# A change to a kernel

A Trainium2 kernel in raw Bass. Each change is traced through the code before it is run; then its result is given, and at the end why.

## The inputs

From the reference program:

~~~python
D_MODEL = 1024
BATCH = 1
SEQ = 128
DEPTH = 2
DEC_BATCH = 1
DEC_SEQ = 512
PAST_LEN = 128
GRID_W = 64
HEAD_DIM = 64
MIX_WIDTH = D_MODEL
GROUP_WIDTH = MIX_WIDTH // 4
N_HEADS_A = GROUP_WIDTH // HEAD_DIM
KV_HEADS_A = 2
Q_PER_KV = N_HEADS_A // KV_HEADS_A
N_HEADS_C = GROUP_WIDTH // HEAD_DIM
N_FOURIER_GROUPS = GROUP_WIDTH // HEAD_DIM
FOURIER_GROUP_DIM = HEAD_DIM
SHORT_CONV = 3
DELTA_CHUNK = 64
Q_BLOCK = 128
ROPE_THETA = 10000.0
D_FF = 2816
N_MOD = 9
EPS = 1e-6
SPLIT_SIZES = (N_HEADS_A * HEAD_DIM, KV_HEADS_A * HEAD_DIM, KV_HEADS_A * HEAD_DIM,
               GROUP_WIDTH, GROUP_WIDTH, GROUP_WIDTH,
               GROUP_WIDTH, GROUP_WIDTH, GROUP_WIDTH, GROUP_WIDTH,
               N_HEADS_C, N_HEADS_C, N_HEADS_C, N_HEADS_C,
               GROUP_WIDTH)
PROJ_WIDTH = sum(SPLIT_SIZES)
kernel_name = 'hybrid_diffusion_parallel_groups_step'
~~~

The reference program's inputs, by name, type and shape:

~~~text
x_prompt: float32 [1, 128, 1024]
x_sample: float32 [1, 512, 1024]
c: float32 [1, 1024]
cache_k: float32 [1, 2, 2, 128, 64]
cache_v: float32 [1, 2, 2, 128, 64]
state_delta: float32 [1, 2, 2, 4, 64, 64]
c_ctx: float32 [1024]
mod_w: float32 [2, 1024, 9216]
mod_b: float32 [2, 9216]
norm_ffn1: float32 [2, 1024]
norm_mix: float32 [2, 1024]
norm_ffn2: float32 [2, 1024]
ffn1_w1: float32 [2, 1024, 2816]
ffn1_w3: float32 [2, 1024, 2816]
ffn1_w2: float32 [2, 2816, 1024]
ffn2_w1: float32 [2, 1024, 2816]
ffn2_w3: float32 [2, 1024, 2816]
ffn2_w2: float32 [2, 2816, 1024]
w_in: float32 [2, 1024, 2576]
w_out: float32 [2, 1024, 1024]
q_norm: float32 [2, 64]
k_norm: float32 [2, 64]
conv_b_w: float32 [2, 3, 256]
conv_c_w: float32 [2, 3, 768]
delta_a_log: float32 [2, 2, 4]
delta_dt_bias: float32 [2, 2, 4]
delta_norm: float32 [2, 64]
final_norm: float32 [1024]
~~~

## The kernel

This version passes the check below. Parts that the changes do not touch are left out, as marked.

~~~python
from contextlib import ExitStack
import concourse.bass as bass
from concourse import mybir
F32 = mybir.dt.float32
F32R = mybir.dt.float32r
ALU = mybir.AluOpType
ACT = mybir.ActivationFunctionType
AX = mybir.AxisListType
P = 128
D = 1024
KC = D // P
DEPTH = 2
CTX, LAT = 128, 512
T = CTX + LAT
NT = T // P
# ... lines 16 to 21 left out
BLK = 256
# ... lines 23 to 27 left out
STREAMS = ((0, 0, CTX), (1, CTX, T))
HALVES = ((0, 320), (320, 640))
V_MODB, V_NORM, V_CONVB, V_CONVC, V_QN, V_KN, V_DN = 0, MODC, MODC + 24, MODC + 30, MODC + 48, MODC + 49, MODC + 50
V_ROWS = MODC + 51
C_QA, C_KA, C_VA, C_GB, C_GC, C_XB, C_QC, C_KC, C_VC, C_ZC, C_XD = 0, 2, 3, 4, 6, 8, 10, 12, 14, 16, 18
COL_ROWS = 2304
# ... lines 34 to 40 stand in the diff
T_ID, T_ONE, T_SC, T_SEL, T_HEAD = 0, 128, 256, 258, 272
T_MASK = T_HEAD
T_NEG = T_MASK + 2 * LEVELS * CELL
T_TRI = T_NEG + 256
T_SUM = T_TRI + 256
T_BC = T_SUM + 98
# ... lines 47 to 64 left out
    def __init__(self, sem, per_layer, credit=0):
        self.sem, self.per_layer, self.credit = sem, per_layer, credit
    def at(self, layer, n):
        return layer * self.per_layer + (n + self.credit)
def build(nc, a, tables, mixer_tables, outs):
    with ExitStack() as ctx:
# ... lines 71 to 73 left out
        def at(name, cols, dt=F32, offset=None):
            off = place[0] if offset is None else offset
            t = nc.alloc_sbuf_tensor_at(name, [P, cols], dt, offset=off)
            if offset is None:
                place[0] = off + (cols * 4 + 31) // 32 * 32
            made[name] = off
            return t
        xT = at("xT", KC * T)[:].rearrange("p (c t) -> p c t", c=KC)
        hh = at("hh", KC * T, F32R)[:].rearrange("p (c t) -> p c t", c=KC)
        hl = at("hl", KC * T, F32R)[:].rearrange("p (c t) -> p c t", c=KC)
# ... lines 84 to 86 left out
        PTt = at("PT", 21 * T)
        PT = PTt[:].rearrange("p (c t) -> p c t", c=21)
        pt0 = made["PT"]
        gh = at("gh", 4 * T, F32R, pt0)[:].rearrange("p (g t) -> p g t", g=4)
        gl = at("gl", 4 * T, F32R, pt0 + 4 * T * 4)[:].rearrange("p (g t) -> p g t", g=4)
# ... lines 92 to 105 left out
        def ar(name, off, cols):
            assert off + cols <= 12288
            return at(name, cols, F32, arena0 + 4 * off)[:]
        ub = ar("ub", 0, U_ALL)
        A0 = U_ALL
        sq7 = ar("sq7", A0, 7 * T).rearrange("p (c t) -> p c t", c=7)
        cv = ar("cv", A0 + 7 * T, 2 * T).rearrange("p (b t) -> p b t", b=2)
        rrow = cv
        xcs = at("xcs", 5 * 256, F32, made["hh"] + 4 * T * 4)[:].rearrange("p (t n) -> p t n", t=5)
        kall = ar("kall", A0 + 1280, T)
        vtok = ar("vtok", A0 + 1920, 6 * 128).rearrange("p (t n) -> p t n", t=6)
        pexp = ar("pexp", A0 + 2688, 2 * T).rearrange("p (b t) -> p b t", b=2)
        pTs = ar("pTs", A0 + 3968, T).rearrange("p (k n) -> p k n", k=5)
        qs = ar("qs", A0 + 4608, 256).rearrange("p (c t) -> p c t", c=2)
        ckr = ar("ckr", A0 + 4864, 128)
        kct = ar("kct", A0 + 4992, 128)
        rtmp = ar("rtmp", A0 + 5120, 512)
        def dn(name, off, d, cols):
            return ar(f"{name}{d}", d * 6144 + off, cols)
        dd = []
        for d in range(2):
# ... lines 127 to 139 stand in the diff
            return 6 + d
        def half(b):
            return slice(CELL * b, CELL * b + CELL)
        def delta_tiles(i):
            return (slice(0, P), slice(0, P)) if i == 0 else (slice(i * P, (i + 1) * P), slice((NT - i) * P, (NT - i + 1) * P))
        oC = PT[:, 0:2, :]
# ... lines 146 to 149 left out
        Sctx = PT[:, 2, 0:512].rearrange("p (d c n) -> p d c n", d=2, c=2)
        Slat = PT[:, 3, 0:512].rearrange("p (d c n) -> p d c n", d=2, c=2)
# ... lines 152 to 155 left out
        mraw = [PTt[:, 12 * T + 2048 * m:12 * T + 2048 * (m + 1)].rearrange("p (k n) -> p k n", k=KC) for m in range(2)]
        mrow = PTt[:, 12 * T + 4096:12 * T + 5120].rearrange("p (m n) -> p m n", m=2)
# ... lines 158 to 164 left out
        mask = lambda d, lv: tcol(T_MASK + (d * LEVELS + lv) * CELL, CELL)
# ... lines 166 to 168 left out
        def bank(b, n=512, at=0):
            return ps_all[:, b * 512 + at:b * 512 + at + n]
        def pair(q):
            return ps_all[:, q * 1024 + 192:q * 1024 + 832]
        def cells(b, at, n=1):
            v = ps_all[:, b * 512:(b + 2) * 512].rearrange("p (k x) -> p k x", k=2)[:, :, at:at + 128 * n]
            return v.rearrange("p k (j x) -> p j k x", j=n)
# ... lines 176 to 213 left out
        pv_used = ev("pv_used", 10)
        f1_done, f1_used, f2_done, f_hi, f_lo = (ev(n, 2) for n in ("f1_done", "f1_used", "f2_done", "f_hi", "f_lo"))
        e_rows, rows_ready, e_ln = ev("e_rows", 1), ev("rows_ready", 1), ev("e_ln", 1)
        sp_x = ev("sp_x", 1)
        gt_done, gt_used, gc_done, gc_ready, gexp_ready, gcol_ready = (ev(n, 1) for n in ("gt_done", "gt_used", "gc_done", "gc_ready", "gexp_ready", "gcol_ready"))
        gr_done, gr_used, kv_done, kv_used = ev("gr_done", 1), ev("gr_used", 1), ev("kv_done", 4), ev("kv_used", 4)
# ... lines 220 to 227 stand in the diff
        fin_x, fin_t, fin_e = S("fin_x"), S("fin_t"), S("fin_e")
        block = ctx.enter_context(nc.Block())
        xrow = PTt[:, 0:NT * D].rearrange("p (t n) -> p t n", t=NT)
        fin_row = PTt[:, NT * D:2 * NT * D].rearrange("p (t n) -> p t n", t=NT)
        def raw_view(s, c, kind):
            if kind == "heads":
# ... lines 234 to 246 left out
        def _(sp):
# ... lines 248 to 276 left out
            for l in range(DEPTH):
# ... lines 278 to 294 left out
                for j in range(4):
# ... lines 296 to 298 left out
                    cols = wout[:, j * BLK:(j + 1) * BLK]
                    sp.wait_ge(raw_free[s].sem, raw_free[s].at(l, use))
                    for c in range(2):
                        sp.dma_start(r[:, c, :], cols[0:256, :].rearrange("(g c q) n -> c g q n", g=2, c=2)[c]).then_inc(raw_full[s], 16)
                    sp.dma_start(r[:, 2:8, :], cols.rearrange("(k p) n -> p k n", p=P)[:, 2:8, :]).then_inc(raw_full[s], 16)
# ... lines 304 to 312 left out
        def _(pool):
# ... lines 314 to 316 left out
            pool.drain().then_inc(vec_zero, 1)
# ... lines 318 to 322 left out
            pool.drain().then_inc(vec_zero, 1)
            def sums(l, st):
                for c in range(1, KC - 1):
                    pool.wait_ge(sq_ready.sem, sq_ready.at(l, 8 * st + c + 1))
                    pool.tensor_tensor(ssum, sqr[:, 0, :] if c == 1 else ssum, sqr[:, c % 2, :], ALU.add).then_inc(sum_ready.sem, 1)
                    pool.drain()
# ... lines 329 to 355 left out
            for l in range(DEPTH):
# ... lines 357 to 385 left out
                pool.drain().then_inc(oz_ready.sem, 1)
# ... lines 387 to 392 left out
                def masked(i, lv):
                    for d in range(2):
                        b, e = dd[d], dv[d]
                        if lv == 1:
                            pool.wait_ge(e["lt"].sem, e["lt"].at(l, i + 1))
                        if lv < 2 and i:
                            pool.wait_ge(e["y"].sem, e["y"].at(l, LEVELS * (i - 1) + (5 if lv else 4)))
                        if lv == 2:
                            pool.wait_ge(e["tt"].sem, e["tt"].at(l, TT_TILE * i + 2))
                        if lv >= 3:
                            pool.wait_ge(e["y"].sem, e["y"].at(l, LEVELS * i + lv - 2))
                        pool.tensor_tensor(b["B0" if lv % 2 == 0 else "B1"], b["LT"][i % 2],
                                           mask(d, lv).rearrange("p (o n) -> p o n", o=1).to_broadcast([P, 4, CELL]),
                                           ALU.mult).then_inc(e["bm"].sem, 1)
                for i in range(NT):
                    for lv in (1, 0, 2, 3, 4, 5):
                        masked(i, lv)
                    if i == 1:
                        for d in range(2):
                            pool.wait_ge(dv[d]["ose"].sem, dv[d]["ose"].at(l, 1))
                        settle(pool)
                        for c in range(2):
                            for g in range(2):
                                pool.dma_start(outs[4][0, one, :, 2 * c + g].rearrange("o d k v -> (o k) d v"),
                                               Sctx[64 * g:64 * g + 64, :, c, 64 * g:64 * g + 64]).then_inc(st_out.sem, 16)
# ... lines 418 to 423 left out
        def _(pe):
            def fp32(out, lhsT, rhs, start=True, stop=True, loose=False):
                return pe.matmul(out, lhsT, rhs, start=start, stop=stop, skip_group_check=loose)
# ... lines 427 to 551 left out
            for l in range(DEPTH):
# ... lines 553 to 628 left out
                for n, c in enumerate((C_QA, C_QA + 1, C_KA)):
                    fp32(bank((2, 3, 6)[n]), tcol(T_ROT), PT[:, c, CTX:T]).then_inc(rot_done.sem, 1)
# ... lines 631 to 689 left out
                for k, (chunk) in enumerate((C_KC, C_KC + 1, C_VC, C_VC + 1)):
# ... lines 691 to 709 left out
                h2 = lambda b: bank(b, 256).rearrange("p (c t) -> p c t", c=2)
                def in_cells(b, at, lhsT, rhs):
                    for h, g in QUADS:
                        r = half(g)
                        mm = fp32(cell(b, at, h, r), lhsT[r, h, :], rhs(r, h))
                    return mm
                def broadcasts(i, d):
                    e, cols = dv[d], delta_tiles(i)[d]
                    if d == 1:
                        pe.wait_ge(dv[0]["lt"].sem, dv[0]["lt"].at(l, i + 1))
                    elif i:
                        for o in range(2):
                            pe.wait_ge(dv[o]["tt"].sem, dv[o]["tt"].at(l, TT_TILE * (i - 1) + 1))
                    for h in range(4):
                        r = 4 * d + h
                        fp32(bank(0, P, P * h), ident[0:8, r:r + 1].to_broadcast([8, P]), gcr[:, cols])
                    for c in range(2):
                        sel = tb[0:8, T_BC + 128 * (2 * d + c):T_BC + 128 * (2 * d + c) + 128]
                        fp32(bank(1, 128, 128 * c), sel, er[:, cols])
                        mm = fp32(bank(1, 128, 256 + 128 * c), sel, PS[0:8, cols])
                    mm.then_inc(e["bcast"].sem, 1)
                def grams(i, d):
                    b, e, cols = dd[d], dv[d], delta_tiles(i)[d]
                    pe.wait_ge(e["diff"].sem, e["diff"].at(l, i + 1))
                    pe.wait_ge(e["staged"].sem, e["staged"].at(l, i + 1))
                    for h in range(4):
                        g, c = 64 * (h % 2), h // 2
                        kT = PT[g:g + 64, C_KC + c, cols]
                        fp32(bank(h % 2, P, c * P), kT, PT[g:g + 64, C_QC + c, cols])
                        mm = fp32(bank(h % 2, P, 256 + c * P), kT, b["kbT"][g:g + 64, c, :])
                    mm.then_inc(e["gram"].sem, 1)
                def first_turn(i):
                    pe.wait_ge(dv[1]["lt"].sem, dv[1]["lt"].at(l, i + 1))
                    for d in range(2):
                        b, e = dd[d], dv[d]
                        pe.wait_ge(e["bm"].sem, e["bm"].at(l, LEVELS * i + 2))
                        mm = in_cells(0, 128 * d, b["B0"], lambda r, h: idc[r, :])
                    mm.then_inc(dv[1]["b1"].sem, 1)
                def levels(i):
                    for lv in range(1, LEVELS):
                        for d in range(2):
# ... lines 751 to 762 stand in the diff
                            if lv == 1:
# ... lines 764 to 770 stand in the diff
                            pe.wait_ge(dv[d]["ose"].sem, dv[d]["ose"].at(l, i))
# ... lines 772 to 815 stand in the diff
                            for g in range(2):
                                fp32(h2(out_bank(d))[64 * g:64 * g + 64, c, :], b["vnew"][:, c, 64 * g:64 * g + 64], AQ[:, 2 * c + g, :],
                                     False, True, loose=True)
                        for c in range(2):
                            mm = fp32(bank(out_bank(d), 128, 256 + 128 * c), b["kdec"][:, c, :], b["vnew"][:, c, :])
                        mm.then_inc(e["os"].sem, 1)
                for d in range(2):
                    broadcasts(0, d)
                    grams(0, d)
# ... lines 825 to 832 stand in the diff
                    u = 4 + c
                    if start:
                        pe.wait_ge(split_full[u].sem, split_full[u].at(l, UN_MIX + 4))
                        pe.wait_ge(acc_used.sem, acc_used.at(l, ACC_OUT + c - 1))
                    return chunk_product(2 + c, u, [(k, k) for k in ks], rhs=h_rhs, start=start, stop=not start)
                head_norm_rows(1, 2)
# ... lines 839 to 865 left out
        def _(act):
            def hi_part(l, s, c, use, un_use, kind, extra=0):
# ... lines 868 to 870 left out
                act.copy(un_view(un[u][0], kind), raw_view(s, c, kind)).then_inc(hi_done[u].sem, 1)
# ... lines 872 to 886 left out
            def modulation(l, n):
                act.wait_ge(mod_free[1].sem, mod_free[1].at(l, 2 * n + 2))
                act.wait_ge(mcol_done.sem, mcol_done.at(l, n))
                act.copy(mrow, mod_rows).then_inc(mrow_ready.sem, 1)
            def feed_forward(l, f, ahead=None):
                ub_ = [0] * 6 if f == 0 else [un_ff2(u) for u in range(6)]
                rb_ = RAW_FF1 if f == 0 else RAW_FF2
                def hi_w13(i, c):
                    for s in range(2):
                        hi_part(l, s, c, rb_ + i, ub_[2 * s + c] + i, "cols", f * OUT_BLOCKS[s])
# ... lines 897 to 900 left out
                def chunk(i, c, more, q=0, mod=False):
# ... lines 902 to 907 left out
                    act.copy(gh[:, bass.ds(2 * (i % 2) + c, 1), :].rearrange("p o t -> p (o t)"), gf[:, c, :]).then_inc(gh_ready.sem, 1)
# ... lines 909 to 935 left out
            for n in range(0, 10, 2):
                act.wait_ge(xt_done, n + 1)
                t, q = n // 2, n % 2
                act.copy(xT[:, 4 * q:4 * q + 4, t * P:(t + 1) * P], bank(n % 4).rearrange("p (c t) -> p c t", c=4)).then_inc(xt_used, 1)
# ... lines 940 to 952 left out
            for l in range(DEPTH):
# ... lines 954 to 956 left out
                def evac(q, c, s, use):
                    u = 2 * s + c
                    act.wait_ge(unit_done[u].sem, unit_done[u].at(l, UN_MIX + use + 1))
                    act.copy(PT[:, bass.ds(q, 1), :].rearrange("p o t -> p (o t)"), pair(2 + c)).then_inc(acc_used.sem, 1)
# ... lines 961 to 971 left out
                act.copy(PS[0:64, :], pair(2)[0:64, :]).then_inc(acc_used.sem, 1)
                act.drain().then_inc(acc_used.sem, 1)
                act.drain().then_inc(proj_done.sem, 1)
                def fourier_features(c):
# ... lines 976 to 978 left out
                    act.copy(xcs, ps_all[:, 2816:4096].rearrange("p (t n) -> p t n", t=5)).then_inc(f1_used.sem, 1)
                def fourier_tokens(c):
                    act.wait_ge(f2_done.sem, f2_done.at(l, c + 1))
                    act.copy(hh[:, 6 + c, :].rearrange("p (t n) -> p t n", t=5), tiles5(4)).then_inc(f_hi.sem, 1)
                for n in range(3):
                    act.activation(sq7[:, n, :], PT[:, NORMS[n], :], ACT.Square)
                for n in range(6):
                    act.wait_ge(cv_ready.sem, cv_ready.at(l, n + 1))
                    act.activation(PT[:, C_QC + n, :], cv[:, n % 2, :], ACT.Silu).then_inc(cv_used.sem, 1)
                    if n < 4:
                        act.drain()
                        sq = act.activation(sq7[:, NORMS.index(C_QC + n), :], PT[:, C_QC + n, :], ACT.Square)
# ... lines 991 to 996 left out
                act.drain()
# ... lines 998 to 1002 left out
                act.copy(hh[:, 2:4, :], PT[:, C_GB:C_GB + 2, :]).then_inc(ob_hi.sem, 1)
                fourier_tokens(1)
                act.wait_ge(tr_done.sem, tr_done.at(l, 1))
                act.copy(vtok[:, 1:5, :], bank(0).rearrange("p (t n) -> p t n", t=4))
                act.copy(vtok[:, 5, :], bank(1, 128))
                act.copy(kct, bank(1, 128, 128))
                act.copy(kall[:, 0:P], bank(1, 128, 256)).then_inc(tr_used.sem, 1)
                def attend(n, latent, part="whole"):
                    w = T if latent else P
# ... lines 1012 to 1016 left out
                    def out(k):
                        act.wait_ge(pT_done.sem, pT_done.at(l, 4 * n + k + 1))
                        if latent:
                            act.copy(pTs, tiles5(4)).then_inc(pT_used.sem, 1)
                        else:
                            act.copy(pTs[:, 0, :], tiles5(4)[:, 0, :]).then_inc(pT_used.sem, 1)
# ... lines 1023 to 1044 left out
                act.drain()
                act.activation(PT[32:40, 9, :], PT[32:40, 9, :], ACT.Exp, scale=-1.0)
                act.drain()
                act.activation(PT[32:40, 9, :], PT[32:40, 9, :], ACT.Ln, bias=ones[32:40, 0:1]).then_inc(e_ln.sem, 1)
                for k in range(4):
                    act.wait_ge(kv_done.sem, kv_done.at(l, k + 1))
                    act.copy((ktok, vtokc)[k // 2][:, k % 2], tiles5((4, 6)[k % 2])).then_inc(kv_used.sem, 1)
# ... lines 1052 to 1056 left out
                act.copy(gcr.rearrange("p (t n) -> p t n", t=5), tiles5(2)[0:8])
                act.activation(er.rearrange("p (t n) -> p t n", t=5), tiles5(2)[0:8], ACT.Exp).then_inc(gr_used.sem, 1)
                def decay(i, d):
                    b, e = dd[d], dv[d]
                    act.wait_ge(e["diff"].sem, e["diff"].at(l, i + 1))
                    act.activation(b["E"], b["E"], ACT.Exp).then_inc(e["decay"].sem, 1)
                def levels(i):
                    for lv in range(1, LEVELS):
                        for d in range(2):
                            b, e = dd[d], dv[d]
                            act.wait_ge(e["y"].sem, e["y"].at(l, LEVELS * i + lv))
# ... lines 1068 to 1098 stand in the diff
                act.wait_ge(nr_done.sem, nr_done.at(l, 2))
                act.activation(PT[0:14, 9, :], pair(0)[0:14, :], ACT.Sqrt, bias=tb[0:14, T_SC + 1:T_SC + 2],
                               scale=1.0 / HEAD).then_inc(nq_ready.sem, 1)
                act.wait_ge(oc_gate.sem, oc_gate.at(l, 1))
                act.copy(hh[:, 4:6, :], oC).then_inc(oc_hi.sem, 1)
                for j in range(1, 4):
# ... lines 1105 to 1116 left out
        def _(ve):
            def lo_part(l, s, c, un_use, kind, frees):
                u = 2 * s + c
                ve.wait_ge(hi_done[u].sem, hi_done[u].at(l, un_use + 1))
                ve.tensor_tensor(un_view(un[u][1], kind), raw_view(s, c, kind), un_view(un[u][0], kind).bitcast(F32),
                                 ALU.subtract).then_inc(split_full[u].sem, 1)
                if frees:
                    ve.drain().then_inc(raw_free[s].sem, 1)
            def inverse_roots(l, st):
# ... lines 1126 to 1128 left out
                ve.drain()
# ... lines 1130 to 1135 left out
            def modulation_ready(l, st):
                gain = lcol[l][:, V_NORM + 8 * st:V_NORM + 8 * st + 8].rearrange("p (c o) -> p c o", o=1).to_broadcast([P, KC, 2])
                ve.scalar_tensor_tensor(mA[:, st], mods[l][:, 24 * st + 8:24 * st + 16, :], 1.0, gain, ALU.add, ALU.mult)
            def norm(l, st):
                def scaled(c):
                    for s, lo, hi in STREAMS:
                        i = ve.scalar_tensor_tensor(t1[:, c % 2, lo:hi], xT[:, c, lo:hi], mA[:, st, c, s:s + 1], ssum[:, lo:hi],
                                                    ALU.mult, ALU.mult)
# ... lines 1144 to 1146 left out
                for c in range(KC):
                    ve.wait_ge(hh_ready.sem, hh_ready.at(l, 8 * st + c + 1))
                    for s, lo, hi in STREAMS:
                        i = ve.scalar_tensor_tensor(hl[:, c, lo:hi], t1[:, c % 2, lo:hi], mods[l][:, 24 * st + c, s:s + 1],
                                                    hh[:, c, lo:hi].bitcast(F32), ALU.add, ALU.subtract)
                    i.then_inc(h_ready.sem, 1)
                    if c + 2 < KC:
                        ve.drain()
                        scaled(c + 2)
            def residual(l, o, q, gate_chunk):
                for s, lo, hi in STREAMS:
                    i = ve.scalar_tensor_tensor(xT[:, o, lo:hi], pair(q)[:, lo:hi], mods[l][:, gate_chunk + o, s:s + 1],
                                                xT[:, o, lo:hi], ALU.mult, ALU.add)
                i.then_inc(acc_used.sem, 1)
            def feed_forward(l, f, ahead=None):
                ub_ = [0] * 6 if f == 0 else [un_ff2(u) for u in range(6)]
                st = 0 if f == 0 else 2
                def lo_w13(i, c):
                    for s in range(2):
                        lo_part(l, s, c, ub_[2 * s + c] + i, "cols", c == 1)
# ... lines 1167 to 1169 left out
                def gated(i, c, q=1):
# ... lines 1171 to 1173 left out
                    ve.scalar_tensor_tensor(gf[:, c, :], pair(q), 0.5, sil[:, c, :], ALU.mult, ALU.mult).then_inc(gf_ready.sem, 1)
                def gated_lo(i, c):
# ... lines 1176 to 1178 left out
                    ve.tensor_tensor(gl[:, g, :].rearrange("p o t -> p (o t)"), gf[:, c, :],
                                     gh[:, g, :].rearrange("p o t -> p (o t)").bitcast(F32), ALU.subtract).then_inc(g_ready.sem, 1)
# ... lines 1181 to 1190 left out
                def step(i, more, mod=False):
# ... lines 1192 to 1198 left out
                    def between(o):
                        if o == 0 and mod:
                            modulation(ml, i + (first - 1))
                            ve.drain()
# ... lines 1203 to 1217 left out
                if f == 0 or l + 1 < DEPTH:
                    ve.drain()
                    modulation_ready(l + f, 1 - f)
                    ve.drain()
# ... lines 1222 to 1236 left out
            ve.drain().then_inc(x_ready, 1)
            for c in range(1, KC - 1):
                ve.wait_ge(sq_ready.sem, sq_ready.at(0, c + 1))
                ve.tensor_tensor(ssum, sqr[:, 0, :] if c == 1 else ssum, sqr[:, c % 2, :], ALU.add).then_inc(sum_ready.sem, 1)
                ve.drain()
# ... lines 1242 to 1247 left out
            ve.drain()
# ... lines 1249 to 1252 left out
            ve.drain()
            modulation_ready(0, 0)
            ve.drain()
            inverse_roots(0, 0)
            for l in range(DEPTH):
# ... lines 1258 to 1272 left out
                def conv(dst, src, w):
                    ve.tensor_scalar(dst, src, vcol[:, w(1):w(1) + 1], None, ALU.mult)
                    ve.drain()
                    for _, lo, hi in STREAMS:
                        ve.scalar_tensor_tensor(dst[:, lo + 1:hi], src[:, lo:hi - 1], vcol[:, w(0):w(0) + 1], dst[:, lo + 1:hi], ALU.mult, ALU.add)
                    ve.drain()
# ... lines 1279 to 1281 left out
                def fourier_lo(c):
                    ve.wait_ge(f_hi.sem, f_hi.at(l, c + 1))
                    ve.tensor_tensor(hl[:, 6 + c, :].rearrange("p (t n) -> p t n", t=5), tiles5(4),
                                     hh[:, 6 + c, :].rearrange("p (t n) -> p t n", t=5).bitcast(F32), ALU.subtract).then_inc(f_lo.sem, 1)
                for n in range(6):
                    if n >= 2:
                        ve.wait_ge(cv_used.sem, cv_used.at(l, n - 1))
                    conv(cv[:, n % 2, :], PT[:, C_QC + n, :], lambda j, n=n: V_CONVC + 6 * j + n).then_inc(cv_ready.sem, 1)
                for c in range(2):
# ... lines 1291 to 1293 left out
                    ve.drain()
                    conv(PT[:, C_GC + c, :], PT[:, C_XB + c, :], lambda j, c=c: V_CONVB + 2 * j + c)
                    ve.drain()
# ... lines 1297 to 1300 left out
                for n, c in enumerate(NORMS):
                    ve.wait_ge(bc_done.sem, bc_done.at(l, n + 1))
                    if n < 3:
                        v = V_QN if n < 2 else V_KN
                        i = ve.scalar_tensor_tensor(PT[:, c, :], PT[:, c, :], vcol[:, v:v + 1], pair(n % 2), ALU.mult, ALU.mult)
                    else:
                        i = ve.tensor_tensor(PT[:, c, :], PT[:, c, :], pair(n % 2), ALU.mult)
                    i.then_inc(bc_used.sem, 1)
                ve.wait_ge(ob_hi.sem, ob_hi.at(l, 1))
                ve.tensor_tensor(hl[:, 2:4, :], PT[:, C_GB:C_GB + 2, :], hh[:, 2:4, :].bitcast(F32), ALU.subtract)
                fourier_lo(1)
                ve.wait_ge(mt_in.sem, mt_in.at(l, 80))
                for n, c in enumerate((C_QA, C_QA + 1, C_KA)):
                    ve.wait_ge(rot_done.sem, rot_done.at(l, n + 1))
                    ve.tensor_tensor(rtmp, bank((2, 3, 6)[n]), ub[:, U_SIN:U_SIN + 512], ALU.mult)
                    ve.tensor_tensor(PT[:, c, CTX:T], PT[:, c, CTX:T], ub[:, U_COS:U_COS + 512], ALU.mult)
                    ve.drain()
                    i = ve.tensor_tensor(kall[:, CTX:T] if c == C_KA else PT[:, c, CTX:T], PT[:, c, CTX:T], rtmp, ALU.add)
                    ve.drain()
                ve.drain().then_inc(roped.sem, 1)
                def attend(n, t, latent, part="whole"):
                    w = T if latent else P
                    def queries(t):
                        ve.tensor_copy(qs, PT[:, C_QA:C_QA + 2, bass.ds(t * P, P)]).then_inc(qs_ready.sem, 1)
                    def peak(k, n=n):
                        j = 4 * (k % 2)
                        ve.wait_ge(s_done.sem, s_done.at(l, 4 * n + k + 1))
                        ve.tensor_reduce(ast[:, j:j + 1], pair(k % 2)[:, 0:w], AX.X, ALU.max)
                        ve.drain()
                        ve.tensor_scalar(ast[:, j + 1:j + 2], ast[:, j:j + 1], -HEAD ** -0.5, None, ALU.mult).then_inc(nmax_ready.sem, 1)
                    def scale(k):
# ... lines 1332 to 1334 left out
                        ve.drain()
                        ve.tensor_scalar(pexp[:, k % 2, 0:w], pexp[:, k % 2, 0:w], ast[:, j + 3:j + 4], None, ALU.mult).then_inc(p_ready.sem, 1)
                    def heads_out(c):
# ... lines 1338 to 1341 left out
                        ve.drain()
                        ve.tensor_tensor(hl[:, c, bass.ds(t * P, P)], o, hs.bitcast(F32), ALU.subtract).then_inc(pv_used.sem, 1)
# ... lines 1344 to 1368 left out
                ve.drain()
# ... lines 1370 to 1372 left out
                ve.drain()
                ve.tensor_scalar(PS[32:40, :], PS[32:40, :], adt[32:40, 2:3], -1.0, ALU.mult, ALU.mult).then_inc(rows_ready.sem, 1)
# ... lines 1375 to 1379 left out
                ve.drain()
                ve.tensor_tensor(gk(G_T), bank(1, 40, 40).rearrange("p (t e) -> p t e", t=NT), gk(G_GC), ALU.subtract)
                ve.drain()
                ve.tensor_scalar(gk(G_T), gk(G_T), 0.0, None, ALU.min).then_inc(gc_ready.sem, 1)
                ve.wait_ge(gexp_ready.sem, gexp_ready.at(l, 1))
                ve.tensor_tensor(gk(G_BG), gk(G_BETA), gk(G_EG), ALU.mult)
                ve.drain().then_inc(gcol_ready.sem, 1)
# ... lines 1387 to 1392 left out
                hx = lambda x: x.rearrange("p (k g) t -> p k (g t)", k=2)
                cg = lambda x: x.rearrange("p (c g) t -> p c g t", c=2)
                def tile(i, d):
                    return 0 if i == 0 else (i, NT - i)[d]
                def col(k, i, d, h, p0=0, p1=P):
                    at = 40 * k + 8 * tile(i, d) + 4 * d + h
                    return gsm[p0:p1, at:at + 1]
                def staging(i, d):
                    b, e, cols = dd[d], dv[d], delta_tiles(i)[d]
                    ve.wait_ge(e["bcast"].sem, e["bcast"].at(l, i + 1))
                    for h in range(4):
                        w = ve.scalar_tensor_tensor(b["E"][:, h, :], bank(0, P, P * h), col(G_GC, i, d, h), negm(d), ALU.subtract, ALU.min)
# ... lines 1405 to 1417 stand in the diff
                    r, o = half(d), half(1 - d)
                    ve.tensor_tensor(cg(b["X"][i % 2])[r], gram[r, 1, :, :, o], cg(b["E"])[r, :, :, o], ALU.mult).then_inc(e["lt"].sem, 1)
                def first_inverse(i):
                    for d in range(2):
                        b, e = dd[d], dv[d]
                        ve.wait_ge(dv[1]["b1"].sem, dv[1]["b1"].at(l, i + 1))
                        ve.tensor_tensor(b["TJ"][:, 0].rearrange("p (k g) t -> p k g t", k=2), id4.rearrange("p (k g) t -> p k g t", k=2),
                                         cells(0, 128 * d)[:, 0].rearrange("p k (g t) -> p k g t", g=2), ALU.subtract).then_inc(e["tt"].sem, 1)
                        ve.tensor_tensor(b["TJ"][:, 1], id4, b["B0"], ALU.subtract).then_inc(e["tt"].sem, 1)
                def scaled_keys(i):
                    for d in range(2):
                        b, e, t = dd[d], dv[d], tile(i, d)
                        for src, k, dst in ((ktok, G_BG, "kbg"), (vtokc, G_BETA, "vb"), (ktok, G_KD, "kdec")):
                            g = gk(k)[:, t, 4 * d:4 * d + 4].rearrange("p (c g u) -> p c g u", c=2, g=2)
                            w = ve.tensor_tensor(b[dst].rearrange("p c (g n) -> p c g n", g=2),
                                                 src[:, :, t, :].rearrange("p c (g n) -> p c g n", g=2),
                                                 g.to_broadcast([P, 2, 2, HEAD]), ALU.mult)
                        w.then_inc(e["kb"].sem, 1)
                def levels(i):
                    for lv in range(1, LEVELS):
                        for d in range(2):
                            b, e = dd[d], dv[d]
                            z = inverse_bank(d)
                            ve.wait_ge(e["p1"].sem, e["p1"].at(l, LEVELS * i + lv))
                            if lv < LEVELS - 1:
# ... lines 1443 to 1449 stand in the diff
                                                         b["TJ"][r, 1].rearrange("p (k g) t -> p k g t", k=2),
                                                         cells(z, 256)[r, 0].rearrange("p k (g t) -> p k g t", g=2), ALU.subtract)
# ... lines 1452 to 1457 stand in the diff
                        e, cols = dv[d], delta_tiles(i)[d]
                        ve.wait_ge(e["os"].sem, e["os"].at(l, i + 1))
                        ve.tensor_tensor(oC[:, :, cols], oC[:, :, cols], bank(out_bank(d), 256).rearrange("p (c t) -> p c t", c=2), ALU.add)
                        for c in range(2):
                            for g in range(2):
                                r = slice(64 * g, 64 * g + 64)
                                sv = St[r, d, c, r]
                                w = ve.scalar_tensor_tensor(sv, sv, col(G_EGL, i, d, 2 * c + g, 64 * g, 64 * g + 64),
                                                            bank(out_bank(d), 64, 256 + 128 * c + 64 * g)[r, :],
                                                            ALU.mult, ALU.add)
                        w.then_inc(e["ose"].sem, 1)
                        ve.drain()
# ... lines 1470 to 1481 stand in the diff
                ve.wait_ge(nq_ready.sem, nq_ready.at(l, 2))
                ve.reciprocal(PT[0:14, 8, :], PT[0:14, 9, :]).then_inc(nrow_ready.sem, 1)
                for c in range(2):
                    ve.wait_ge(bc_done.sem, bc_done.at(l, 8 + c))
                    ve.scalar_tensor_tensor(oC[:, c, :], oC[:, c, :], vcol[:, V_DN:V_DN + 1], pair(c % 2), ALU.mult, ALU.mult).then_inc(bc_used.sem, 1)
                ve.drain()
                ve.tensor_tensor(oC, oC, PT[:, C_ZC:C_ZC + 2, :], ALU.mult).then_inc(oc_gate.sem, 1)
                ve.wait_ge(oc_hi.sem, oc_hi.at(l, 1))
                ve.tensor_tensor(hl[:, 4:6, :], oC, hh[:, 4:6, :].bitcast(F32), ALU.subtract).then_inc(oc_lo.sem, 1)
                for j in range(1, 4):
                    s, use = (2, 0, 1, 2)[j], (3, 4, 4, 4)[j]
                    for c in range(2):
                        lo_part(l, s, c, UN_MIX + (use - 1 if 2 * s + c == 3 else use), "cols", c == 1)
# ... lines 1495 to 1500 left out
                ve.drain()
# ... lines 1502 to 1504 left out
            for c in range(KC):
                ve.scalar_tensor_tensor(xT[:, c, :], xT[:, c, :], fcol[:, c:c + 1], ssum, ALU.mult, ALU.mult).then_inc(fin_x, 1)
# ... lines 1507 to 1518 left out
def _tables():
# ... lines 1520 to 1525 left out
    for lv in range(LEVELS):
        n = 2 ** lv
        m = (((i // (2 * n)) == (j // (2 * n))) & (j // n % 2 == 0) & (i // n % 2 == 1))[0:CELL, 0:CELL]
        for d, v in enumerate((m, m.T)):
            at = T_MASK + (d * LEVELS + lv) * CELL
# ... lines 1531 to 1581 left out
def kernel(**inputs):
# ... lines 1583 to 1591 left out
    for name, value in zip(("tables", "mixer_tables"), _tables()):
        arrays[name] = value
        extra.append(nc.dram_tensor(name, value.shape, F32, kind="ExternalInput").ap())
# ... lines 1595 to 1598 left out
~~~

## The check

Each version is built for the chip and then run in the instruction-level simulator with its race detector on. The run must end, and the outputs must be finite and agree with the reference within bounds. A version can fail by a data race, a semaphore race, a deadlock, NaN or inf, wrong values, a read of memory that it has not written, or a refusal by the build. The simulator fills memory that was never written with NaN and refuses most reads of bytes that still belong to an earlier tile.

## Change 1, to the kernel above

~~~diff
--- before.py
+++ after.py
@@ -34,7 +34,7 @@
 COL_XD = 2320
 LEVELS = 6
 TT_TILE = LEVELS + 2
-YE_TILE = LEVELS + 1
+YE_TILE = LEVELS
 CELL = 64
 QUADS = ((0, 0), (2, 1), (1, 0), (3, 1), (2, 0), (0, 1), (3, 0), (1, 1))
 NORMS = (C_QA, C_QA + 1, C_KA, C_KC, C_KC + 1, C_QC, C_QC + 1)
@@ -127,13 +127,14 @@
             f4 = lambda n, o: dn(n, o, d, 512).rearrange("p (h t) -> p h t", h=4)
             f2 = lambda n, o: dn(n, o, d, 256).rearrange("p (c t) -> p c t", c=2)
             fc = lambda n, o: dn(n, o, d, 256).rearrange("p (h t) -> p h t", h=4)
-            spare = PTt[:, (C_VC, C_XD)[d] * T:(C_VC, C_XD)[d] * T + 512].rearrange("p (h t) -> p h t", h=4)
-            dd.append(dict(E=f4("dE", 0), AQ=(f4("dAQ", 512), spare), LT=(fc("dLTa", 1024), fc("dLTb", 1280)),
+            spare = PTt[:, (C_VC, C_XD)[d] * T:(C_VC, C_XD)[d] * T + 1280]
+            a3 = lambda n: spare[:, n:n + 512].rearrange("p (h t) -> p h t", h=4)
+            dd.append(dict(E=f4("dE", 0), AQ=(f4("dAQ", 512), a3(0), a3(512)), W=fc("dW", 3840), LT=(fc("dLTa", 1024), fc("dLTb", 1280)),
                            X=(fc("dXa", 1536), fc("dXb", 1792)), B0=fc("dB0", 2048), B1=fc("dB1", 2304), Y=fc("dY", 2560),
                            TJ=dn("dTJ", 2816, d, 512).rearrange("p (j h t) -> p j h t", j=2, h=4), TF=f4("dTF", 3328),
                            kbg=f2("dkbg", 4096), vb=f2("dvb", 4352),
                            kdec=f2("dkdec", 4608), nwT=f2("dnwT", 4864), vnew=f2("dvnew", 5120),
-                           qg=(f2("dqg", 5376), f2("dqh", 5888)), kbT=f2("dkbT", 5632)))
+                           qg=(f2("dqg", 5376), f2("dqh", 5888), spare[:, 1024:1280].rearrange("p (c t) -> p c t", c=2)), kbT=f2("dkbT", 5632)))
         def inverse_bank(d):
             return 2 + 2 * d
         def out_bank(d):
@@ -220,8 +221,8 @@
         oz_ready = ev("oz_ready", 1)
         dv = [dict((n, ev(f"{n}{d}", k * NT)) for n, k in (
             ("bcast", 1), ("diff", 1), ("decay", 1), ("staged", 1), ("gram", 1), ("lt", 1), ("bm", LEVELS), ("b1", 1), ("tt", TT_TILE),
-            ("y", LEVELS), ("ye", YE_TILE), ("p1", LEVELS), ("kb", 1),
-            ("wt", 1), ("wte", 1), ("vn", 1), ("vne", 1), ("os", 1), ("ose", 1))) for d in range(2)]
+            ("y", LEVELS), ("ye", YE_TILE), ("p1", LEVELS - 1), ("kb", 1),
+            ("wt", 2), ("wte", 2), ("vn", 1), ("vne", 1), ("os", 1), ("ose", 1))) for d in range(2)]
         st_out = ev("st_out", 16 * 4)
         oc_ready, oc_gate, oc_hi, oc_lo = ev("oc_ready", 1), ev("oc_gate", 1), ev("oc_hi", 1), ev("oc_lo", 1)
         kv_out = ev("kv_out", 32)
@@ -751,12 +752,8 @@
                             b, e = dd[d], dv[d]
                             pe.wait_ge(e["bm"].sem, e["bm"].at(l, LEVELS * i + lv + 1))
                             pe.wait_ge(e["tt"].sem, e["tt"].at(l, TT_TILE * i + (lv + 1 if lv > 1 else 1)))
-                            if lv == 1 and i:
-                                pe.wait_ge(e["vne"].sem, e["vne"].at(l, i))
                             in_cells(inverse_bank(d), 0, b["B0" if lv % 2 == 0 else "B1"],
                                      lambda r, h: b["TJ"][r, 0, h, :]).then_inc(e["y"].sem, 1)
-                        if i + 1 < NT and lv < 5:
-                            (broadcasts if lv % 2 else grams)(i + 1, lv // 3)
                         for d in range(2):
                             b, e = dd[d], dv[d]
                             pe.wait_ge(e["ye"].sem, e["ye"].at(l, YE_TILE * i + lv))
@@ -764,7 +761,11 @@
                                 pe.wait_ge(e["tt"].sem, e["tt"].at(l, TT_TILE * i + 2))
                             in_cells(inverse_bank(d), 128, b["TJ"][:, 1], lambda r, h: b["Y"][r, h, :])
                             in_cells(inverse_bank(d), 256, b["Y"], lambda r, h: b["TJ"][r, 1, h, :]).then_inc(e["p1"].sem, 1)
-                def join(i):
+                        if i + 1 < NT and lv < 5:
+                            (broadcasts if lv % 2 else grams)(i + 1, lv // 3)
+                        if i and lv < 5:
+                            (corner, keys_in, new_values, state_out)[lv - 1](i - 1)
+                def cross(i):
                     for d in range(2):
                         pe.wait_ge(dv[d]["tt"].sem, dv[d]["tt"].at(l, TT_TILE * i + TT_TILE - 1))
                         if i:
@@ -772,44 +773,44 @@
                     for h in range(4):
                         for d in range(2):
                             mm = fp32(bank(out_bank(d), CELL, 256 + CELL * h)[half(1 - d), :],
-                                      dd[d]["X"][i % 2][half(d), h, :], dd[d]["TJ"][half(d), 0, h, :])
+                                      dd[d]["X"][i % 2][half(d), h, :], dd[d]["W"][half(d), h, :])
                             if h == 3:
                                 mm.then_inc(dv[d]["y"].sem, 1)
+                def corner(i):
                     for d in range(2):
                         pe.wait_ge(dv[d]["tt"].sem, dv[d]["tt"].at(l, TT_TILE * i + TT_TILE))
                         pe.wait_ge(dv[d]["ye"].sem, dv[d]["ye"].at(l, YE_TILE * i + LEVELS))
                     for h in range(4):
                         for d in range(2):
                             mm = fp32(bank(out_bank(d), CELL, CELL * h)[half(d), :],
-                                      dd[d]["Y"][half(1 - d), h, :], dd[d]["TF"][half(1 - d), h, half(1 - d)])
+                                      dd[d]["W"][half(1 - d), h, :], dd[d]["TF"][half(1 - d), h, half(1 - d)])
                             if h == 3:
-                                mm.then_inc(dv[d]["p1"].sem, 1)
-                def state_step(i):
+                                mm.then_inc(dv[d]["wt"].sem, 1)
+                def keys_in(i):
+                    for d in range(2):
+                        b, e = dd[d], dv[d]
+                        pe.wait_ge(e["kb"].sem, e["kb"].at(l, i + 1))
+                        pe.wait_ge(e["wte"].sem, e["wte"].at(l, 2 * i + 1))
+                        for h in range(4):
+                            g, c = 64 * (h % 2), h // 2
+                            mm = fp32(h2(out_bank(d))[g:g + 64, c, :], b["kbg"][:, c, g:g + 64], b["TF"][:, h, :])
+                        mm.then_inc(e["wt"].sem, 1)
+                def new_values(i):
                     St = Slat if i else Sctx
                     for d in range(2):
                         b, e = dd[d], dv[d]
-                        pe.wait_ge(e["kb"].sem, e["kb"].at(l, i + 1))
-                        pe.wait_ge(e["ye"].sem, e["ye"].at(l, YE_TILE * i + YE_TILE))
-                        if i + 1 < NT:
-                            pe.wait_ge(dv[1]["lt"].sem, dv[1]["lt"].at(l, i + 2))
-                        for h in range(4):
-                            g, c = 64 * (h % 2), h // 2
-                            mm = fp32(h2(d)[g:g + 64, c, :], b["kbg"][:, c, g:g + 64], b["TF"][:, h, :])
-                        mm.then_inc(e["wt"].sem, 1)
+                        pe.wait_ge(e["wte"].sem, e["wte"].at(l, 2 * i + 2))
+                        for c in range(2):
+                            fp32(bank(out_bank(d), 128, 256 + 128 * c), b["nwT"][:, c, :], St[:, d, c, :])
+                            for g in range(2):
+                                mm = fp32(bank(out_bank(d), 64, 256 + 128 * c + 64 * g), b["TF"][:, 2 * c + g, :], b["vb"][:, c, 64 * g:64 * g + 64],
+                                          False, True, loose=True)
+                        mm.then_inc(e["vn"].sem, 1)
+                def state_out(i):
+                    St = Slat if i else Sctx
                     for d in range(2):
                         b, e = dd[d], dv[d]
-                        pe.wait_ge(e["wte"].sem, e["wte"].at(l, i + 1))
-                        for c in range(2):
-                            fp32(h2(inverse_bank(d))[:, c, :], b["nwT"][:, c, :], St[:, d, c, :])
-                            for g in range(2):
-                                mm = fp32(bank(inverse_bank(d), 64, 128 * c + 64 * g), b["TF"][:, 2 * c + g, :], b["vb"][:, c, 64 * g:64 * g + 64],
-                                          False, True, loose=True)
-                        mm.then_inc(e["vn"].sem, 1)
-                    if i + 1 < NT:
-                        first_turn(i + 1)
-                    for d in range(2):
-                        b, e = dd[d], dv[d]
-                        qg, AQ = b["qg"][i % 2], b["AQ"][i % 2]
+                        qg, AQ = b["qg"][i % 3], b["AQ"][i % 3]
                         pe.wait_ge(e["vne"].sem, e["vne"].at(l, i + 1))
                         for c in range(2):
                             fp32(h2(out_bank(d))[:, c, :], St[:, d, c, :], qg[:, c, :])
@@ -825,8 +826,13 @@
                 first_turn(0)
                 for i in range(NT):
                     levels(i)
-                    join(i)
-                    state_step(i)
+                    if i + 1 < NT:
+                        first_turn(i + 1)
+                    cross(i)
+                corner(NT - 1)
+                keys_in(NT - 1)
+                new_values(NT - 1)
+                state_out(NT - 1)
                 for d in range(2):
                     pe.wait_ge(dv[d]["ose"].sem, dv[d]["ose"].at(l, NT))
                 def first_out(c, ks, start):
@@ -1068,31 +1074,37 @@
                             act.copy(b["Y"].rearrange("p (k g) t -> p k (g t)", k=2), cells(inverse_bank(d), 0)[:, 0]).then_inc(e["ye"].sem, 1)
                         if i + 1 < NT and lv in (2, 4):
                             decay(i + 1, lv // 4)
-                def join(i):
-                    hc = lambda x: x.rearrange("p (h t) -> p h t", h=4)
+                        if i and lv < 4:
+                            (corner, keys_in, new_values)[lv - 1](i - 1)
+                hc = lambda x: x.rearrange("p (h t) -> p h t", h=4)
+                def cross(i):
                     for d in range(2):
                         b, e = dd[d], dv[d]
                         act.wait_ge(e["y"].sem, e["y"].at(l, LEVELS * i + LEVELS))
-                        act.copy(b["Y"][half(1 - d)], hc(bank(out_bank(d), 256, 256)[half(1 - d), :])).then_inc(e["ye"].sem, 1)
+                        act.copy(b["W"][half(1 - d)], hc(bank(out_bank(d), 256, 256)[half(1 - d), :])).then_inc(e["ye"].sem, 1)
+                def corner(i):
                     for d in range(2):
                         b, e = dd[d], dv[d]
-                        act.wait_ge(e["p1"].sem, e["p1"].at(l, LEVELS * i + LEVELS))
-                        act.mul(b["TF"][half(d), :, half(1 - d)], hc(bank(out_bank(d), 256)[half(d), :]), -1.0).then_inc(e["ye"].sem, 1)
-                def state_step(i):
+                        act.wait_ge(e["wt"].sem, e["wt"].at(l, 2 * i + 1))
+                        act.mul(b["TF"][half(d), :, half(1 - d)], hc(bank(out_bank(d), 256)[half(d), :]), -1.0).then_inc(e["wte"].sem, 1)
+                def keys_in(i):
                     for d in range(2):
                         b, e = dd[d], dv[d]
-                        act.wait_ge(e["wt"].sem, e["wt"].at(l, i + 1))
-                        act.mul(b["nwT"], bank(d, 256).rearrange("p (c t) -> p c t", c=2), -1.0).then_inc(e["wte"].sem, 1)
+                        act.wait_ge(e["wt"].sem, e["wt"].at(l, 2 * i + 2))
+                        act.mul(b["nwT"], bank(out_bank(d), 256).rearrange("p (c t) -> p c t", c=2), -1.0).then_inc(e["wte"].sem, 1)
+                def new_values(i):
                     for d in range(2):
                         b, e = dd[d], dv[d]
                         act.wait_ge(e["vn"].sem, e["vn"].at(l, i + 1))
-                        act.copy(b["vnew"], bank(inverse_bank(d), 256).rearrange("p (c t) -> p c t", c=2)).then_inc(e["vne"].sem, 1)
+                        act.copy(b["vnew"], bank(out_bank(d), 256, 256).rearrange("p (c t) -> p c t", c=2)).then_inc(e["vne"].sem, 1)
                 for d in range(2):
                     decay(0, d)
                 for i in range(NT):
                     levels(i)
-                    join(i)
-                    state_step(i)
+                    cross(i)
+                corner(NT - 1)
+                keys_in(NT - 1)
+                new_values(NT - 1)
                 act.wait_ge(oc_ready.sem, oc_ready.at(l, 1))
                 act.activation(PT[:, 4:6, :], oC, ACT.Square).then_inc(sq7_ready.sem, 1)
                 hi_cols(2, 3, 3, extra=1)
@@ -1405,13 +1417,13 @@
                     w.then_inc(e["diff"].sem, 1)
                     bb = bank(1).rearrange("p (k c t) -> p k c t", k=2, c=2)
                     ve.tensor_tensor(b["kbT"], bb[:, 1], PT[:, C_KC:C_KC + 2, cols], ALU.mult)
-                    ve.tensor_tensor(b["qg"][i % 2], bb[:, 0], PT[:, C_QC:C_QC + 2, cols], ALU.mult).then_inc(e["staged"].sem, 1)
+                    ve.tensor_tensor(b["qg"][i % 3], bb[:, 0], PT[:, C_QC:C_QC + 2, cols], ALU.mult).then_inc(e["staged"].sem, 1)
                 def products(i, d):
                     b, e = dd[d], dv[d]
                     ve.wait_ge(e["decay"].sem, e["decay"].at(l, i + 1))
                     ve.wait_ge(e["gram"].sem, e["gram"].at(l, i + 1))
                     gram = ps_all[:, 0:1024].rearrange("p (g k c t) -> p k c g t", g=2, k=2, c=2)
-                    ve.tensor_tensor(cg(b["AQ"][i % 2]), gram[:, 0], cg(b["E"]), ALU.mult)
+                    ve.tensor_tensor(cg(b["AQ"][i % 3]), gram[:, 0], cg(b["E"]), ALU.mult)
                     for g in range(2):
                         r = half(g)
                         ve.tensor_tensor(cg(b["LT"][i % 2])[r], gram[r, 1, :, :, r], cg(b["E"])[r, :, :, r], ALU.mult)
@@ -1443,7 +1455,7 @@
                                 tj = b["TJ"].rearrange("p j (k g) t -> p j k (g t)", k=2)
                                 ve.tensor_tensor(tj, tj, cells(z, 128, 2), ALU.subtract).then_inc(e["tt"].sem, 1)
                             else:
-                                ve.tensor_tensor(hx(b["TJ"][:, 0]), hx(b["TJ"][:, 0]), cells(z, 128)[:, 0], ALU.subtract).then_inc(e["tt"].sem, 1)
+                                ve.tensor_tensor(hx(b["W"][half(d)]), hx(b["TJ"][half(d), 0]), cells(z, 128)[half(d), 0], ALU.subtract).then_inc(e["tt"].sem, 1)
                                 for g in range(2):
                                     r = half(g)
                                     w = ve.tensor_tensor(b["TF"][r, :, r].rearrange("p (k g) t -> p k g t", k=2),
@@ -1452,6 +1464,8 @@
                                 w.then_inc(e["tt"].sem, 1)
                         if i + 1 < NT and lv < 5:
                             (staging if lv % 2 else products)(i + 1, lv // 3)
+                        if i and lv == 4:
+                            state_step(i - 1)
                 def state_step(i):
                     St = Slat if i else Sctx
                     for d in range(2):
@@ -1470,12 +1484,13 @@
                 for d in range(2):
                     staging(0, d)
                     products(0, d)
+                first_inverse(0)
                 for i in range(NT):
-                    first_inverse(i)
-                    if i:
-                        state_step(i - 1)
+                    levels(i)
+                    if i + 1 < NT:
+                        ve.drain()
+                        first_inverse(i + 1)
                     scaled_keys(i)
-                    levels(i)
                 state_step(NT - 1)
                 ve.drain().then_inc(oc_ready.sem, 1)
                 lo_cols(2, 3)
~~~

### Trace

1. Hunks in diff order.
- `YE_TILE` goes from 7 to 6.
- `dd`: `spare` widens to 1280 columns; `AQ` gets three slots (dAQ plus two in spare); new `W` at arena offset 3840; `qg` gets a third slot in spare.
- Events: `p1` goes from `LEVELS` (6) to `LEVELS - 1` (5) per tile; `wt` and `wte` go from 1 to 2.
- PE `levels`: the `vne` wait goes; `broadcasts`/`grams` move after the `p1` products; tile i-1's corner, keys, values and state steps run inside levels of tile i.
- PE `join`/`state_step` become `cross`, `corner`, `keys_in`, `new_values`, `state_out`, on banks 6+d.
- PE main loop: levels(i), first_turn(i+1), cross(i), with a tail for the last tile.
- ACT: the same split, `W` in place of `Y`, loop rearranged.
- VE: `% 3` for `qg` and `AQ`; level 5 writes `W[half(d)]` instead of `TJ`; `state_step(i-1)` moves to level 4; `first_inverse` moves ahead of the tile.

2. Space. `TF` runs 3328 to 3840 and `kbg` starts at 4096, so `W` takes 3840 to 4096, exactly 256 words inside the d-stride of 6144. `spare` covers two PT chunks: 14 and 15 for d=0, 18 and 19 for d=1, within 21. Slots are 0-511, 512-1023 and 1024-1279. No overlap appears among the printed names. The left-out arena lines cannot be judged.

3. Count `y` and `ye`. PE levels gives `y` five times and cross once (`mm.then_inc(dv[d]["y"].sem, 1)`), so 6 per tile, matching `LEVELS`. ACT levels gives `ye` five times and cross once, so 6, matching the new `YE_TILE`. PE's level wait `YE_TILE * i + lv` is 7 for tile 1 level 1, which is 6 plus 1. Corner's wait for 6i+6 is the cross copy. These agree.

4. Count `tt`. `first_inverse` adds 2, levels 1 to 4 add 1 each, and level 5 adds 2: total 8, matching `TT_TILE`. Cross waits 8i+7, the `W` write; corner waits 8i+8, the `TF` write. `wt` and `wte` each get 2 per tile (corner, keys), and the waits are 2i+1 and 2i+2. Agreed.

5. Count `p1`. The removed join held `mm.then_inc(dv[d]["p1"].sem, 1)`, the sixth increment of a tile; that line is now on `wt`. The remaining producer is in PE levels: `in_cells(inverse_bank(d), 256, ...).then_inc(e["p1"].sem, 1)`, once per level for lv 1 to 5, so 5 per tile per direction. The declaration says 5 as well. The consumers: ACT's old wait on `p1` in join is gone. VE levels has `ve.wait_ge(e["p1"].sem, e["p1"].at(l, LEVELS * i + lv))`. Is that line in a hunk? It stands just before `if lv < LEVELS - 1:`; the nearest hunk opens after it, at the `tj = ...` line. So it still uses a stride of 6.

6. Tile 0 by hand, layer 0. VE waits `p1` at 1 to 5 and PE raises 1 to 5. These match. Staging for tile 1: PE level 1 runs broadcasts(1,0) after `p1`=1; VE level 1 posts `tt`=3 and then staging. PE level 2 wants `tt` 3, which is posted. Broadcasts at level 3 want `lt` of d=0 at 2, posted by VE products at level 2; grams at levels 2 and 4 follow. Pool's mask for tile 1 level 1 wants `lt` 2 and `y` 5, both reached in tile 0. first_turn(1) then wants `lt` 2 and `bm` 8, and VE `first_inverse(1)` gets `b1` 2 and raises `tt` to 9 and 10. Tile 0 finishes.

7. Possible races before tile 1. `first_inverse(1)` writes `TJ`, last read by PE in the level 5 products that VE has already awaited through `p1` 5; VE's own reads of `TJ` are followed by `ve.drain()`. Cross(0) reads `W[half(d)]` after `tt` 7, while ACT writes the other half after `y` 6. Tile 1's first matmul into the inverse bank waits `tt` 9, which VE posts after its level 5 reads and the drain. No unordered access stands out here.

8. Tile 1, level 1, d=0. PE waits `tt` 9, posts `y` 7; ACT copies and posts `ye` 7; PE waits `tt` 10 and posts `p1`, which reaches 5+1 = 6. VE asks for `LEVELS * 1 + 1` = 7. It stops.

9. Can something else bring the seventh? Only PE's level 2 products of tile 1. Before them PE must pass `e["tt"].at(l, TT_TILE * i + (lv + 1 ...))` = 8+3 = 11. `tt` stands at 10; the eleventh increment is VE's `TJ` subtract at level 1, which lies behind the wait for 7. PE cannot reach it through another path: between the levels it runs broadcasts(2,0), which waits `tt` 9, and corner(0), which waits `tt` 8 and `ye` 6. Both pass and neither touches `p1`. The Trainium skill's page on DVE state calls VE's queue in-order, so VE cannot reach later work. The cycle is PE on `tt`, VE on `p1`.

10. Does `credit` or a left-out line add an increment? `at` adds a fixed credit, and `ev("...", k * NT)` passes none for these; with credit zero, tile 0's counts of 1 to 5 fit exactly. The printed lines show no sixth increment anywhere in the changed PE loop, and other engines only wait on `p1`.

11. Remaining places, briefly. `state_step(i-1)` at VE level 4 and the three-slot `qg`/`AQ` first matter at tile 1 level 4, which is not reached. New operands in `corner` and `cross` use half-partition rows starting at 0 or 64 on PE, and ACT and VE touch PSUM, which both engines may access.

12. Weighing. The stride mismatch on `p1` is certain on every schedule and is met at tile 1 of the first layer, before any use of the new slots. No race was found in tile 0. The forecast is a hang: VE waits for `p1` 7 while PE waits for `tt` 11.

Verdict before the run: it deadlocks (chance of passing: 3 in 100).

### Result

The version deadlocked.

~~~text
DeadlockException: Deadlock detected!
simulate(): machine quiescent with 63 timeline(s) still parked — deadlock:
  core 0 I-12538: parked on SemWait { wait: SyncWait { sync_type: semaphore, id: 217, ant_name: Some("y0"), wait_mode: sem_ge_imm, wait_value: Some(8), wait_reg: None }, receive_overhead_ns: 8 }
  core 0 I-14765: parked on SemWait { wait: SyncWait { sync_type: semaphore, id: 219, ant_name: Some("p10"), wait_mode: sem_ge_imm, wait_value: Some(7), wait_reg: None }, receive_overhead_ns: 7 }
[cut]
~~~

## Trying a fix

Steps 5 and 8 found it: the message's `p10` is `p1` for d=0, parked at 7 where five increments per tile make 6. `y0` at 8 is downstream. The VE wait, the only printed one on `p1`, must use stride `LEVELS - 1`, as declared.

~~~diff
--- before.py
+++ after.py
@@ -1451,5 +1451,5 @@
                             b, e = dd[d], dv[d]
                             z = inverse_bank(d)
-                            ve.wait_ge(e["p1"].sem, e["p1"].at(l, LEVELS * i + lv))
+                            ve.wait_ge(e["p1"].sem, e["p1"].at(l, (LEVELS - 1) * i + lv))
                             if lv < LEVELS - 1:
                                 tj = b["TJ"].rearrange("p j (k g) t -> p j k (g t)", k=2)
~~~

Tile 1 level 1 now asks for 6, which PE posts, and layer 1 starts at 25, as declared. The wait order across tiles closes no other cycle, and the three slots of `qg` and `AQ` outlive `state_out(i - 1)`. What the hang hid may still show: `W` at 3840 or the wider `spare` could overlap a left-out user. The printed uses look ordered, so a pass is more likely. Chance of passing: 84 in 100.

The patched version passed the check.

The run confirms that the stride on the VE wait was the only fault that this check finds in this version; the patched version was not run on a chip. The patch cures it by making the wait ask for the count that PE reaches. It gives up nothing of the change, neither a third slot nor an overlap, and the check passes with no other line changed. It does not prove each hunk alone.

## Why change 1 failed

The deciding rule comes from the code: a wait's stride has to equal the increments that its semaphore gets per tile. In the kernel before the change, `join` gave the sixth increment of `p1` in each tile, so the stride of `LEVELS` was right. The skill page on hangs lists unsatisfiable semaphore waits, so a chip would hang too (not run).

The trace in hindsight. The forecast was right. Steps 5, 8 and 9 decided it.

Step 11 is false where it says that `state_step(i-1)` and the three-slot buffers "first matter at tile 1 level 4". That holds for `state_step(0)` only. The third `qg` slot is first written by `staging(2, 0)` at VE tile 1 level 1, and the third `AQ` slot by `products(2, 0)` at level 2, both behind the stopped wait.

Step 2 is false where it says that no overlap appears among the printed names: `mraw` and `mrow` take the columns of `PTt` from `12 * T` to `12 * T + 5120`, chunks 12 to 19, which include both `spare` ranges, so only the time of use keeps them apart. In the arena, `ub`, `sq7` and `cv` together cover the columns from 0 to `A0 + 9 * T`, and so the columns 3840 to 4096 of `W` for d=0; there too only the time of use keeps them apart. Step 2 also leaves the arena's unprinted lines open. The pass of the patched version settles the doubts on banks and slots for this check.

Step 10 takes zero credit on the definition of `ev`, which is left out; the results bear it out.

To carry over. When a change moves one increment of a per-tile semaphore to another semaphore, recount the increments per tile and compare them with the stride in every remaining wait on it, including waits outside the diff's hunks.
